# A change to a kernel

A Trainium2 kernel in raw Bass. Each change is traced through the code before it is run; then its result is given, and at the end why.

## The inputs

From the reference program:

~~~python
D_MODEL = 1024
BATCH = 1
SEQ = 256
DEPTH = 1
DEC_BATCH = 1
DEC_SEQ = 64
PAST_LEN = 512
CHUNK = 64
N_META = 16
H_R = 8
HEAD_R = 64
D_R = H_R * HEAD_R
LORA_W = 64
LORA_A = 64
LORA_G = 128
RWKV_IN = 3 * D_R + LORA_W + LORA_A + LORA_G
RWKV_SPLITS = (D_R, 2 * D_R, 3 * D_R, 3 * D_R + LORA_W, 3 * D_R + LORA_W + LORA_A)
LNX_EPS = 64e-5
H_F = 8
HEAD_F = 64
D_F = H_F * HEAD_F
FOX_IN = 3 * D_F + H_F
Q_BLOCK = 128
D_IN = RWKV_IN + FOX_IN
D_MIX = D_R + D_F
N_KEYS = 128
N_EXPERTS = N_KEYS * N_KEYS
PEER_HEADS = 8
PEER_TOPK = 16
D_KEY = 256
D_KEY_HALF = D_KEY // 2
PEER_BLOCK = 256
ALPHA = (2.0 * DEPTH) ** 0.25
BETA = (8.0 * DEPTH) ** -0.25
LN_EPS = 1e-5
kernel_name = 'rwkv7_fox_peer_streaming_step'
~~~

The reference program's inputs, by name, type and shape:

~~~text
x_prompt: float32 [1, 256, 1024]
x_sample: float32 [1, 64, 1024]
state_rwkv_shift: float32 [1, 1, 1, 1792]
state_rwkv_wkv: float32 [1, 1, 8, 64, 64]
cache_fox_k: float32 [1, 1, 512, 8, 64]
cache_fox_v: float32 [1, 1, 512, 8, 64]
cache_fox_logf: float32 [1, 1, 512, 8]
meta_tokens: float32 [16, 1024]
ln_in_g: float32 [1024]
ln_in_b: float32 [1024]
w_in: float32 [1, 1024, 3336]
rwkv_mix: float32 [1, 1792]
rwkv_w0: float32 [1, 512]
rwkv_w2: float32 [1, 64, 512]
rwkv_a0: float32 [1, 512]
rwkv_a2: float32 [1, 64, 512]
rwkv_g2: float32 [1, 128, 512]
rwkv_k_k: float32 [1, 512]
rwkv_k_a: float32 [1, 512]
rwkv_r_k: float32 [1, 8, 64]
rwkv_lnx_g: float32 [1, 512]
rwkv_lnx_b: float32 [1, 512]
fox_b_f: float32 [1, 8]
fox_norm_g: float32 [1, 512]
w_out: float32 [1, 1024, 1024]
ln1_g: float32 [1, 1024]
ln1_b: float32 [1, 1024]
peer_w_q: float32 [1, 1024, 2048]
peer_keys1: float32 [1, 128, 128]
peer_keys2: float32 [1, 128, 128]
peer_u: float32 [1, 16384, 1024]
peer_v: float32 [1, 16384, 1024]
ln2_g: float32 [1, 1024]
ln2_b: float32 [1, 1024]
~~~

## The kernel

This version passes the check below. Parts that the changes do not touch are left out, as marked.

~~~python
from contextlib import ExitStack
import numpy as np
import concourse.bass as bass
from concourse import mybir
ALU = mybir.AluOpType
ACT = mybir.ActivationFunctionType
AX_X = mybir.AxisListType.X
F32 = mybir.dt.float32
F32R = mybir.dt.float32r
U32 = mybir.dt.uint32
P = 128
D = 1024
KT = D // P
N_META, SEQ, DEC, PAST = 16, 256, 64, 512
TP = N_META + SEQ
T = TP + DEC
TQ = T - N_META
H, HD = 8, 64
NJ = H * HD // P
RW_TILES = 14
CH = 64
PADP = -(-TP // CH) * CH
TC = PADP + DEC
NG = TC // P
QB = 104
NVB = -(-TP // QB)
NQB = SEQ // P
KEYS = PAST + DEC
MEAN_BANK, VAR_BANK = 2, 3
NORM_ORDER = [list(range(KT)), list(range(KT)), [2, 3, 0, 1, 4, 5, 6, 7]]
KX = HD + 1
NK = 128
XQ = 4
PH = 8
ALPHA = 2.0 ** 0.25
LN_EPS = 1e-5
LNX_EPS = 64e-5
NEG = -1.0e30
NI = NK
RIT = 4
NGR = TQ // 4
GATED, PAIRED, GRID0 = 9, 10, 11
E0 = RIT * GRID0
OH_SLOTS = 8
LOW = -3.0e38
CDEC = -float(np.exp(-0.5))
COLS = {}
# ... lines 48 to 53 left out
NCOL = _n
V_ITEMS, K_ITEMS, Q_ITEMS = 4, NJ, NJ
RW_ORDER = [12, 13, 4, 5, 6, 7, 0, 1, 2, 3, 8, 9, 10, 11]
I_K = V_ITEMS
I_Q = I_K + K_ITEMS
I_RW = I_Q + Q_ITEMS
I_WO = I_RW + RW_TILES
I_WQ = I_WO + KT
N_ITEMS = I_WQ + 2 * PH
RAWS, HIS = 3, 2
POOL_ITEMS = [*range(I_RW + 1, I_RW + 10), I_WO, I_WO + 1, *range(I_WQ + 1, N_ITEMS)]
PROMPT_UNITS = [("p", h, b) for h in range(H) for b in range(NQB)]
UNITS = (PROMPT_UNITS[:10] + [("s", 0, 0), ("s", 1, 0)] + PROMPT_UNITS[10:13] + [("s", 2, 0), ("s", 3, 0)]
         + PROMPT_UNITS[13:])
NU = len(UNITS)
FILL = ["G0", "G1", "F0", "G2", "F1", "G3", "M0", "B0", "B1", "B2", "V0", "M1", "F2", "V1", "F3"]
def taken(f):
    act = FILL[f][0] in "GVF"
    return act, sum((x[0] in "GVF") == act for x in FILL[:f + 1])
def kind_of(f):
    return (FILL[f][0], int(FILL[f][1])) if 0 <= f < len(FILL) else ("", 0)
def hi_count(f):
    when = sorted((g + (1 if x[0] == "F" else 2), x[0] == "V", g) for g, x in enumerate(FILL) if x[0] in "VF")
    return [g for _, _, g in when].index(f) + 1
def chunk_tokens(g):
    a = max(P * g, N_META)
    if g < NG - 1:
        return [(a, a - N_META, P * g + P - a)]
    return [(a, a - N_META, TP - a), (PADP, TP - N_META, DEC)]
def unit_shape(u):
    kind, a, b = u
    if kind == "s":
        return P, KEYS, [(0, 64)] + [(64 + P * i, P) for i in range(4)]
    keys = N_META + P * b + P
    tiles = [(k0, min(QB, keys - k0)) for k0 in range(0, keys, QB)]
    return P, keys, tiles
def build(nc, xT, cols, wbig, wf, w2a2, g2, keysT, ckT, cv, clf, s0T, uT, vE,
          yT, wkvo, ko, vpo, vso, lfo, sho):
    ctx = ExitStack()
    with ctx:
        BASE, SBUF_END = 16512, 229368
        MAIN = P * T * 4
        TAIL = BASE + MAIN
        def at(name, shape, off, dt=F32):
            return nc.alloc_sbuf_tensor_at(name, list(shape), dt, offset=off)
        class Region:
            def __init__(self, start, end):
                self.pos, self.end = start, end
            def put(self, name, shape, dt=F32):
                n = int(np.prod(shape[1:])) * 4
                n = -(-n // 32) * 32
                t = at(name, shape, self.pos, dt)
                self.pos += n
                assert self.pos <= self.end, (name, self.pos - self.end)
                return t
        def sem(name):
            return ctx.enter_context(nc.semaphore(name))
# ... lines 111 to 139 left out
        W = at("W", [P, NI, TQ], BASE)
# ... lines 141 to 161 left out
        XF = last.put("XF", [P, KT, TQ])
        SQF = last.put("SQF", [P, KT, TQ])
        SDF = last.put("SDF", [P, TQ])
# ... lines 165 to 187 left out
        SD = m.put("SD", [P, T])
        DL = m.put("DL", [P, NJ, TC // CH])
# ... lines 190 to 197 left out
        pr = m.put("pr", [P, 2, KEYS])
        pt = m.put("pt", [P, 2, 5 * P])
        st = m.put("st", [P, 2, 4])
# ... lines 201 to 204 left out
        NR = g.put("NR", [P, 2, NJ, 2, CH])
        AK = g.put("AK", [P, 2, NJ, 2, CH])
        Tn = g.put("Tn", [P, 2, NJ, CH])
        TT = g.put("TT", [P, 2, NJ, CH])
        Xs = g.put("Xs", [P, 2, NJ, CH])
        Nm = g.put("Nm", [P, 2, NJ, CH])
        AX = g.put("AX", [P, H, P])
# ... lines 212 to 216 left out
        MT = g.put("MT", [P, 2, NJ, HD])
# ... lines 218 to 220 left out
        QT = at("QT", [P, 2 * PH, TQ], att_at)
# ... lines 222 to 229 left out
        AA = m.put("AA", [P, NJ, TC])
        Zs = at("Zs", [P, 2, NJ, HD], m.pos)
        pb = m.put("pb", [P, 3, TC + 1])
        BH = [m.put("BH0", [P, TC]), m.put("BH1", [P, TC]), at("BH2", [P, TC], w2s_at), at("BH3", [P, TC], ones8_at)]
# ... lines 234 to 236 left out
        FSQ = sq.put("FSQ", [P, NJ, TQ])
        GSQ = sq.put("GSQ", [P, NJ, P])
        GSD = sq.put("GSD", [P, NJ, P])
        r2 = Region(sq.end, SBUF_END)
        AR = r2.put("AR", [P, 2, NJ, TC])
        LS = r2.put("LS", [P, NJ, TC])
        PS = ctx.enter_context(nc.psum_tensor("PS", [P, 8, 512], F32))
# ... lines 244 to 254 left out
        s_sc, s_max, s_exp, s_norm, s_tr, s_tev, s_pv, s_oev = (
            sem(x) for x in ("s_sc", "s_max", "s_exp", "s_norm", "s_tr", "s_tev", "s_pv", "s_oev"))
        s_tanh, s_lora, s_loev = (sem(x) for x in ("s_tanh", "s_lora", "s_loev"))
        s_ls, s_d, s_lprev, s_dprev, s_kksq, s_n2, s_n2m, s_rn, s_kkrt, s_prep = (
            sem(x) for x in ("s_ls", "s_d", "s_lprev", "s_dprev", "s_kksq", "s_n2", "s_n2m", "s_rn", "s_kkrt", "s_prep"))
# ... lines 260 to 281 left out
        s_h1s, s_xf, s_wfh, s_wfl, s_nr = (sem(x) for x in ("s_h1s", "s_xf", "s_wfh", "s_wfl", "s_nr"))
        def col(name, k=0, n=1, rows=P):
            c = COLS[name] + k
            return colv[0:rows, c:c + n]
        def over(ap2, n):
            return ap2.unsqueeze(1).to_broadcast([ap2.shape[0], n, ap2.shape[1]])
        def along(ap2, n):
            return ap2.unsqueeze(2).to_broadcast([ap2.shape[0], ap2.shape[1], n])
        def flat(t3, a, n):
            return t3[:].rearrange("p x y -> p (x y)")[:, a:a + n]
        def head(h):
            return h // 2, HD * (h % 2)
        CHUNKS = (slice(0, CH), slice(CH, P))
        block = ctx.enter_context(nc.Block())
        @block.sync
        def _(sp):
# ... lines 298 to 306 left out
            def load(i):
                if i >= RAWS:
                    sp.wait_ge(s_item, i - RAWS + 1)
                sp.dma_start(raw[i % RAWS][:], wbig[i]).then_inc(s_raw[i % RAWS], 16)
# ... lines 311 to 321 left out
            def store(x):
                if x < NVB:
                    n = min(QB, TP - QB * x)
                    sp.dma_start(vpo[QB * x:QB * x + n, :], vp[0:n, x, :]).then_inc(s_out, 16)
                if x == NVB:
                    sp.dma_start(vso, vs[HD:P, 4, :]).then_inc(s_out, 16)
                if x == NVB + 1:
                    sp.wait_ge(s_pev, K_ITEMS)
                    sp.dma_start(ko, kx[0:HD, :, :]).then_inc(s_out, 16)
                if x == NVB + 2:
                    sp.wait_ge(s_logf, 1)
                    sp.dma_start(lfo, lf[:, 2, :]).then_inc(s_out, 16)
            for i in range(I_RW, I_WO):
# ... lines 335 to 345 left out
                if 4 <= i - I_RW < NVB + 7:
                    store(i - I_RW - 4)
            sp.wait_ge(s_shift, RW_TILES)
            sp.dma_start(sho, shs[:]).then_inc(s_out, 16)
            for i in range(I_WO, N_ITEMS):
# ... lines 351 to 388 left out
            def own(ins):
                n[0] += 1
                ins.then_inc(s_pool, 1)
                pool.wait_ge(s_pool, n[0])
            def select(t, pattern, op, base, cm, fill):
                own(nc.gpsimd.affine_select(out=t, in_=t, pattern=pattern, compare_op=op, fill=fill, base=base,
                                            channel_multiplier=cm))
# ... lines 396 to 428 left out
            def wlo_of(i):
                pool.wait_ge(s_whi, i + 1)
                nc.gpsimd.tensor_tensor(wlo[i % RAWS][:], raw[i % RAWS][:], whi[i % HIS][:].bitcast(F32),
                                        ALU.subtract).then_inc(s_wlo_pool, 1)
# ... lines 433 to 454 left out
            def lo(c, q):
                pool.wait_ge(s_hhi2, c + 1)
                cols_ = slice(256 * (q % 2), 256 * (q % 2) + 256)
                nc.gpsimd.tensor_tensor(hlo[q // 2 % 4][:, cols_], hraw[q // 2 % 4][:, cols_], hhiq[q % 4][:].bitcast(F32),
                                        ALU.subtract).then_inc(s_hlo2, 1)
# ... lines 460 to 483 left out
        def _(act):
            n = [0]
            def own(ins):
                n[0] += 1
                ins.then_inc(s_act, 1)
                act.wait_ge(s_act, n[0])
            def A(out, in_, f, **kw):
                return nc.scalar.activation(out, in_, f, **kw)
            def norm_squares(n, X, S):
                for j, k in enumerate(NORM_ORDER[n]):
                    act.wait_ge(s_xc, KT * n + j + 1)
                    A(S[:, k, :], X[:, k, :], ACT.Square).then_inc(s_sq, 1)
            def norm_root(n, sd):
                act.wait_ge(s_var, n + 1)
                A(sd, PS[:, VAR_BANK, 0:sd.shape[1]], ACT.Sqrt, bias=LN_EPS).then_inc(s_sd, 1)
            def whi_of(i):
                act.wait_ge(s_raw[i % RAWS], 16 * (i // RAWS + 1))
                if i >= HIS:
                    act.wait_ge(s_item, i - HIS + 1)
                A(whi[i % HIS][:], raw[i % RAWS][:], ACT.Copy).then_inc(s_whi, 1)
# ... lines 504 to 515 left out
                    A(dst[0:HD, 2 * j, :], b[0:HD, 0:n_t], ACT.Copy, scale=scale)
                    A(dst[0:HD, 2 * j + 1, :], b[HD:P, 0:n_t], ACT.Copy, scale=scale).then_inc(s_pev, 1)
                    return
                r = i - I_RW
                t = RW_ORDER[r]
                if r >= 3:
                    act.wait_ge(s_xm, r - 2)
                    act.wait_ge(s_shift, r - 2)
                s = pb[:, r % 3, :]
                A(s[:, 1:TP + 1], b[:, 0:TP], ACT.Copy)
                A(s[:, PADP + 1:TC + 1], b[:, TP:T], ACT.Copy).then_inc(s_pev, 1)
            def attention(s):
                if s < NU:
                    rows, keys, _ = unit_shape(UNITS[s])
                    act.wait_ge(s_max, s + 1)
                    if s >= 2:
                        act.wait_ge(s_tr, s - 1)
                    b = 2 if UNITS[s][0] == "s" else 2 + s % 2
                    A(pr[0:rows, s % 2, 0:keys], flat(PS, 512 * b, keys)[0:rows], ACT.Exp,
                      bias=st[0:rows, s % 2, 1:2], accum_out=st[0:rows, s % 2, 2:3]).then_inc(s_exp, 1)
                if 1 <= s <= NU:
                    u = s - 1
                    rows, _, tiles = unit_shape(UNITS[u])
                    act.wait_ge(s_tr, u + 1)
                    if u >= 2:
                        act.wait_ge(s_pv, u - 1)
                    b = 4 if UNITS[u][0] == "s" else 4 + u % 2
                    full = sum(w == QB for _, w in tiles)
                    parts = [(0, 1, 64), (1, 5, P)] if UNITS[u][0] == "s" else [(0, full, QB)] * (full > 0)
                    if UNITS[u][0] == "p" and full < len(tiles):
                        parts.append((full, full + 1, tiles[-1][1]))
                    for a, z, w in parts:
                        ins = A(pt[0:w, u % 2, P * a:P * z].rearrange("p (x r) -> p x r", r=P)[:, :, 0:rows],
                                flat(PS, 512 * b + P * a, P * (z - a))[0:w].rearrange("p (x r) -> p x r", r=P)[:, :, 0:rows],
                                ACT.Copy)
                    ins.then_inc(s_tev, 1)
                if 2 <= s < NU + 2:
                    u = s - 2
                    kind, a, qb = UNITS[u]
                    act.wait_ge(s_pv, u + 1)
                    if kind == "s":
                        A(oT[:, a, SEQ:TQ], PS[:, 6 + u % 2, 0:DEC], ACT.Copy).then_inc(s_oev, 1)
                    else:
                        rows = unit_shape(UNITS[u])[0]
                        j, o_ = head(a)
                        A(oT[o_:o_ + HD, j, P * qb:P * qb + rows], PS[o_:o_ + HD, 6 + u % 2, 0:rows],
                          ACT.Copy).then_inc(s_oev, 1)
            norm_squares(0, xin, SQ0)
            whi_of(0)
            norm_root(0, SD[:])
# ... lines 566 to 574 left out
            act.wait_ge(s_fz, 1)
            own(A(lf[:, 1, :], lf[:, 1, :], ACT.Exp, scale=-1.0))
            A(lf[:, 1, :], lf[:, 1, :], ACT.Ln, bias=1.0).then_inc(s_fe, 1)
            def channels(r):
                if r == 1:
                    act.wait_ge(s_xm, 1)
                    A(xm[0:HD, 12, :], xm[0:HD, 12, :], ACT.Tanh).then_inc(s_tanh, 1)
                if r == 2:
                    act.wait_ge(s_xm, 2)
                    A(xm[:, 13, :], xm[:, 13, :], ACT.Sigmoid).then_inc(s_tanh, 1)
                    for j in range(NJ):
                        act.wait_ge(s_lora, 2 * j + 1)
                        A(AR[:, 0, j, :], PS[:, 6, 0:TC], ACT.Sigmoid, bias=col("w0", j)).then_inc(s_loev, 1)
                        act.wait_ge(s_lora, 2 * j + 2)
                        A(AA[:, j, :], PS[:, 7, 0:TC], ACT.Sigmoid, bias=col("a0", j)).then_inc(s_loev, 1)
                if 3 <= r < 3 + NJ:
                    j = r - 3
                    act.wait_ge(s_xm, 2 + j + 1)
                    if j == 3:
                        act.wait_ge(s_logf, 2)
                    A(BH[j][:], xm[:, NJ + j, :], ACT.Square, scale=col("k_k", j)).then_inc(s_kksq, 1)
                if r == 4:
                    act.wait_ge(s_ls, 1)
                    A(AR[:, 1, :, :], LS[:], ACT.Exp, scale=CDEC).then_inc(s_d, 1)
                if r == 5:
                    act.wait_ge(s_lprev, 1)
                    A(AR[:, 0, :, :], AR[:, 0, :, :], ACT.Exp, scale=CDEC).then_inc(s_dprev, 1)
                if r == 6:
                    A(LS[:], LS[:], ACT.Exp, scale=-CDEC).then_inc(s_dprev, 1)
                if r == 7:
                    act.wait_ge(s_rn, NJ)
                    for j in range(NJ):
                        A(BH[j][:], BH[j][:], ACT.Sqrt).then_inc(s_kkrt, 1)
            for i in range(I_WO):
                if 2 <= i < I_WO - 1:
                    whi_of(i + 1)
                if i >= I_RW:
                    attention(2 * (i - I_RW))
                evacuate(i)
                if i >= I_RW:
                    attention(2 * (i - I_RW) + 1)
                    channels(i - I_RW)
            for s in range(2 * RW_TILES, NU + 2):
                attention(s)
            def fill(f):
                kind, x = kind_of(f - 1)
                if kind == "M":
                    act.wait_ge(s_fill_dve, taken(f - 1)[1])
                    A(GSQ[:], AR[:, 0, :, P * x:P * x + P], ACT.Square).then_inc(s_gsq, 1)
                if kind == "F":
                    act.wait_ge(s_fn, x + 1)
                    A(MXh[:, x, :], oT[:, x, :], ACT.Copy).then_inc(s_mxh, 1)
                kind, x = kind_of(f - 2)
                if kind == "V":
                    act.wait_ge(s_gy, x + 1)
                    (a, z, w), = chunk_tokens(x)
                    A(MXh[:, NJ:KT, z:z + w], AR[:, 0, :, a:a + w], ACT.Copy).then_inc(s_mxh, 1)
                kind, x = kind_of(f)
                if kind and kind in "GVF":
                    act.wait_ge(s_fill, f + 1)
                    b = PS[:, 6 + f % 2, :]
                if kind == "G":
                    A(xm[:, NJ + x, :], b[:, 0:TC], ACT.Copy).then_inc(s_fill_act, 1)
                if kind == "V":
                    A(GSD[:].rearrange("p j t -> p (j t)"), b, ACT.Sqrt, bias=LNX_EPS).then_inc(s_fill_act, 1)
                if kind == "F":
                    A(FSQ[:, x, :], b[:, 0:TQ], ACT.Sqrt, bias=1e-6).then_inc(s_fill_act, 1)
            act.wait_ge(s_oev, NU)
            act.wait_ge(s_out, 16 * (NVB + 4))
            for gi in range(NG):
                for k, dst in enumerate((AX, bN, kN, vN)):
                    act.wait_ge(s_nat, 4 * gi + k + 1)
                    if k == 0 and gi:
                        act.wait_ge(s_ya, gi)
                    src = PS[:, 6 + k % 2, :].rearrange("p (h c) -> p h c", c=HD)
# ... lines 650 to 670 left out
                A(AR[:, 0, :, P * gi:P * gi + P].rearrange("p j (c t) -> p j c t", c=2),
                  PS[:, 2:4, 0:NJ * CH].rearrange("p c (j t) -> p j c t", t=CH), ACT.Copy).then_inc(s_yaev, 1)
            fill(len(FILL))
            whi_of(I_WO)
            whi_of(I_WO + 1)
            act.wait_ge(s_gc, 1)
            A(GSQ[:], AR[:, 0, :, P * (NG - 1):TC], ACT.Square).then_inc(s_gsq, 1)
            act.wait_ge(s_fill, len(FILL) + 2)
            A(GSD[:].rearrange("p j t -> p (j t)"), PS[:, 7, :], ACT.Sqrt, bias=LNX_EPS).then_inc(s_fill_act, 1)
            act.wait_ge(s_gy, NG)
            for a, z, w in chunk_tokens(NG - 1):
# ... lines 682 to 691 left out
            def quarter(c, q, load):
                if q % 2 == 0:
                    act.wait_ge(s_hraw[q // 2 % 4], load)
                if not isinstance(c, int) or c >= 4:
                    act.wait_ge(s_up_mm, c - 3)
                A(hhiq[q % 4][:], hraw[q // 2 % 4][:, 256 * (q % 2):256 * (q % 2) + 256], ACT.Copy).then_inc(s_hhi2, 1)
            def query(q):
                act.wait_ge(s_item, I_WQ + q + 1)
                A(QT[:, q, :], PS[:, (I_WQ + q) % 2, 0:TQ], ACT.Copy).then_inc(s_qev, 1)
            def score(h):
                act.wait_ge(s_scp, h + 1)
                A(scores[:, h].rearrange("p u s k -> p (u s k)"), flat(PS, 512 * (2 + 2 * (h % 3)), 6 * NK),
                  ACT.Copy).then_inc(s_scev, 1)
# ... lines 705 to 715 left out
            def gelu(e, slot, direct):
                act.wait_ge(s_up_mm, e * 4 + 4)
                up_ = PS[:, slot % 4, 0:TQ]
                A(W[:, bass.ds(e, 1), :].rearrange("p a t -> p (a t)") if direct else up_, up_, ACT.Gelu).then_inc(s_gelu, 1)
            act.wait_ge(s_out, 16 * (NVB + 6))
            act.wait_ge(s_rconst, 1)
            def up_rest(k, direct=(True,) * RIT, blank=False):
                for e in range(RIT):
                    for x in range(4 if e or not isinstance(k, int) or k else 0):
                        quarter(k * 16 + (4 * e + x), 4 * e + x, k * 32 + 16 * (e // 2 + 1))
                    if blank:
                        A(W[:, bass.ds(k * RIT + (E0 - RIT + e), 1), :].rearrange("p a t -> p (a t)"),
                          unit[:].to_broadcast([P, TQ]), ACT.Copy).then_inc(s_blank, 1)
                    if e or not isinstance(k, int) or k:
                        gelu(k * 4 + (e - 1), e - 1, direct[e])
# ... lines 731 to 733 left out
            act.wait_ge(s_gexp, 1)
            A(best[:], best[:], ACT.Exp).then_inc(s_gate, 1)
            with act.Fori(GATED, GRID0) as k:
                up_rest(k)
# ... lines 738 to 740 left out
            def down_w(e, s):
                A(Wh[s][:], W[:, bass.ds(e, 1), :].rearrange("p a t -> p (a t)"), ACT.Copy).then_inc(s_wh, 1)
            def down_first(b):
                act.wait_ge(s_vfirst[b], 16)
                A(hhv[b][:], vraw0[b][:], ACT.Copy).then_inc(s_vhi, 1)
            def down_v(b, s, load):
                slot = 2 - 2 * s + b
                act.wait_ge(s_vraw[slot], load)
                A(hhv[2 * s + b][:], hraw[slot][:], ACT.Copy).then_inc(s_vhi, 1)
            def down(e, s, load):
                act.wait_ge(s_down, e * 2 - 2)
                down_w(e, s)
                for b in range(2):
                    act.wait_ge(s_down, e * 2 + (b - 3))
                    down_v(b, s, load)
# ... lines 756 to 777 left out
            for j in range(KT):
                act.wait_ge(s_nr, 2 * KT + j + 1)
                A(XF[:, j, :], XF[:, j, :], ACT.Identity, bias=col("ln2_b", j), scale=col("ln2_g", j)).then_inc(s_yf, 1)
        @block.tensor
        def _(pe):
            mm = nc.tensor.matmul
            def mean_part(n, j, X, c1):
                ins = mm(PS[:, MEAN_BANK, 0:X.shape[2]], c1[:], X[:, NORM_ORDER[n][j], :], start=(j == 0), stop=(j == KT - 1))
                if j == KT - 1:
                    ins.then_inc(s_mean, 1)
            def variance(n, S, c1):
                for j, k in enumerate(NORM_ORDER[n]):
                    pe.wait_ge(s_sq, KT * n + j + 1)
                    ins = mm(PS[:, VAR_BANK, 0:S.shape[2]], c1[:], S[:, k, :], start=(j == 0), stop=(j == KT - 1))
                ins.then_inc(s_var, 1)
            def three(out, whi_, wlo_, xhi, xlo, start, stop):
                mm(out, whi_, xhi, start=start, stop=False)
                mm(out, whi_, xlo, start=False, stop=False)
                return mm(out, wlo_, xhi, start=False, stop=stop)
            def hold(bank, n):
                for _ in range(n):
                    mm(PS[:, bank, 0:P], ones[:], ones[:], start=True, stop=True)
# ... lines 800 to 805 left out
            def forget_logits():
                pe.wait_ge(s_wfl, 1)
                pe.wait_ge(s_hlo, KT)
                for k in range(KT):
                    w = slice(H * k, H * k + H)
                    ins = three(PS[0:H, 2, 0:T], wfh[:, w], wfl[:, w], hTh[:, k, :], hTl[:, k, :], k == 0, k == KT - 1)
                ins.then_inc(s_f, 1)
            def split(i):
                pool_did = sum(x <= i for x in POOL_ITEMS)
                if i in POOL_ITEMS:
                    pe.wait_ge(s_wlo_pool, pool_did)
                else:
                    pe.wait_ge(s_wlo, i + 1 - pool_did)
            def item(i, xh, xl, ready=None, between=None, ks=range(KT)):
                if ks[0] == 0:
                    split(i)
                w, v = whi[i % HIS], wlo[i % RAWS]
                for k in ks:
                    if ready is not None:
                        pe.wait_ge(ready, k + 1)
                    if k == KT // 2 and between is not None:
                        between()
                    ins = three(PS[:, i % 2, 0:xh.shape[2]], w[:, P * k:P * k + P], v[:, P * k:P * k + P], xh[:, k, :], xl[:, k, :],
                                k == 0, k == KT - 1)
                if ks[-1] == KT - 1:
                    ins.then_inc(s_item, 1)
            def scores_of(s):
                kind, a, qb = UNITS[s]
                rows, keys, tiles = unit_shape(UNITS[s])
                solo = s == 0 or "s" in (kind, UNITS[s - 1][0])
                if s:
                    pe.wait_ge(s_exp, s if solo else s - 1) if (solo or s >= 2) else None
                if kind == "p":
                    out = PS[0:rows, 2 + s % 2, :]
                    mm(out[:, 0:keys], qx[:, a, P * qb:P * qb + rows], kx[:, a, 0:keys], start=True, stop=False)
                    mm(out[:, N_META + P * qb:keys], ident[0:rows, 0:rows], amask[0:rows, 0:rows], start=False,
                       stop=True).then_inc(s_sc, 1)
                    return
                pe.wait_ge(s_cache, 80)
                for e in range(2):
                    h, o_ = 2 * a + e, HD * e
                    mm(PS[o_:o_ + HD, 2, :], qx[:, h, SEQ:TQ], ckx[:, h, :], start=True, stop=True)
                    mm(PS[o_:o_ + HD, 3, 0:DEC], qx[:, h, SEQ:TQ], kx[:, h, TP:T], start=True, stop=False)
                    ins = mm(PS[o_:o_ + HD, 3, 0:DEC], ident[0:HD, 0:HD], amask[0:HD, 0:HD], start=False, stop=True)
                ins.then_inc(s_sc, 1)
            def transposes_of(u):
                kind = UNITS[u][0]
                rows, _, tiles = unit_shape(UNITS[u])
                pe.wait_ge(s_norm, u + 1)
                if u:
                    solo = "s" in (kind, UNITS[u - 1][0])
                    if solo or u >= 2:
                        pe.wait_ge(s_tev, u if solo else u - 1)
                b = 4 if kind == "s" else 4 + u % 2
                for i, (k0, w) in enumerate(tiles):
                    ins = nc.tensor.transpose(flat(PS, 512 * b + P * i, rows)[0:w], pr[0:rows, u % 2, k0:k0 + w],
                                              ident[0:rows, 0:rows])
                ins.then_inc(s_tr, 1)
            def values_of(u):
                kind, a, qb = UNITS[u]
                rows, _, tiles = unit_shape(UNITS[u])
                pe.wait_ge(s_tev, u + 1)
                if u >= 2:
                    pe.wait_ge(s_oev, u - 1)
                if u == 4:
                    pe.wait_ge(s_loev, 8)
                if u >= 7 and u % 2 and (u - 7) // 2 < NJ:
                    pe.wait_ge(s_n2m, (u - 7) // 2 + 1)
                for e in range(2 if kind == "s" else 1):
                    h = 2 * a + e if kind == "s" else a
                    o_ = head(h)[1]
                    q0, qn = (HD * e, DEC) if kind == "s" else (0, rows)
                    for i, (k0, w) in enumerate(tiles):
                        v = (vs if kind == "s" else vp)[0:w, i, HD * h:HD * h + HD]
                        ins = mm(PS[o_:o_ + HD, 6 + u % 2, 0:qn], v, pt[0:w, u % 2, P * i + q0:P * i + q0 + qn],
                                 start=(i == 0), stop=(i == len(tiles) - 1))
                ins.then_inc(s_pv, 1)
            def attention(s):
                if s < NU:
                    scores_of(s)
                if 1 <= s <= NU:
                    transposes_of(s - 1)
                if 2 <= s < NU + 2:
                    values_of(s - 2)
            V0 = [QB * b for b in range(NVB)]
            assert V0[-1] == T - P
            for i in range(V_ITEMS):
                split(i)
                for kk in range(2):
                    k = 2 * i + kk
                    pe.wait_ge(s_hlo, k + 1)
                    for b, t0 in enumerate(V0):
                        w, v = whi[i % HIS][:, 512 * kk:512 * kk + 512], wlo[i % RAWS][:, 512 * kk:512 * kk + 512]
                        ins = three(PS[:, 4 + b, :], hTh[:, k, t0:t0 + P], hTl[:, k, t0:t0 + P], w, v,
                                    k == 0, k == KT - 1)
                ins.then_inc(s_item, 1)
                if i == 0:
                    forget_logits()
            def channels(r):
                if r == 2:
                    pe.wait_ge(s_tanh, 1)
                    pe.wait_ge(s_oev, 2 * r)
                    for j in range(NJ):
                        if j:
                            pe.wait_ge(s_loev, 2 * j - 1)
                        mm(PS[:, 6, 0:TC], w2s[0:HD, P * j:P * j + P], xm[0:HD, 12, :], start=True,
                           stop=True).then_inc(s_lora, 1)
                        if j:
                            pe.wait_ge(s_loev, 2 * j)
                        mm(PS[:, 7, 0:TC], w2s[HD:P, P * j:P * j + P], xm[HD:P, 12, :], start=True,
                           stop=True).then_inc(s_lora, 1)
            def within(r):
                if 4 <= r < 4 + NJ:
                    j = r - 4
                    pe.wait_ge(s_kksq, j + 1)
                    pe.wait_ge(s_oev, 2 * r - 2)
                    mm(PS[:, 7, 0:TC], blk[:], BH[j][:], start=True, stop=True).then_inc(s_n2, 1)
                attention(2 * r)
            for i in range(I_K, I_WO):
                if i - I_K >= 2:
                    pe.wait_ge(s_pev, i - I_K - 1)
                r = i - I_RW
                if i == I_K:
                    hold(7, 2)
                if i == I_K + 1:
                    hold(7, 13)
                if i == I_RW:
                    hold(7, 10)
                if r < 0:
                    t0 = N_META if i >= I_Q else 0
                    item(i, hTh[:, :, t0:T], hTl[:, :, t0:T])
                    continue
                if r == 0:
                    item(i, hTh, hTl)
                    pe.wait_ge(s_negc, 48 * H)
                    pe.wait_ge(s_vev, 4)
                    pe.wait_ge(s_pev, K_ITEMS + Q_ITEMS)
                    attention(0)
                else:
                    item(i, hTh, hTl, between=lambda: within(r))
                attention(2 * r + 1)
                channels(r)
            for s in range(2 * RW_TILES, NU + 2):
                attention(s)
            def fill(f):
                if f >= 2:
                    by_act, n = taken(f - 2)
                    pe.wait_ge(s_fill_act if by_act else s_fill_dve, n)
                kind, x = kind_of(f)
                b = PS[:, 6 + f % 2, :]
                if kind == "G":
                    pe.wait_ge(s_tanh, 2)
                    ins = mm(b[:, 0:TC], g2s[:, P * x:P * x + P], xm[:, 13, :], start=True, stop=True)
                if kind == "B":
                    ins = mm(b, blk[:], xm[:, 0:NJ, :].rearrange("p j t -> p (j t)")[:, 512 * x:512 * x + 512], start=True,
                             stop=True)
                if kind == "M":
                    pe.wait_ge(s_yev, 2 * x + 2)
                    ins = mm(b.rearrange("p (j t) -> p j t", j=NJ), blk[:], AR[:, 0, :, P * x:P * x + P], start=True, stop=True)
                if kind == "V":
                    pe.wait_ge(s_gsq, x + 1)
                    ins = mm(b, blk[:], GSQ[:].rearrange("p j t -> p (j t)"), start=True, stop=True)
                if kind == "F":
                    pe.wait_ge(s_osq, 1)
                    ins = mm(b[:, 0:TQ], blk[:], FSQ[:, x, :], start=True, stop=True)
                ins.then_inc(s_fill, 1)
            pe.wait_ge(s_oev, NU)
            hold(5, 30)
            for gi in range(NG):
                tok = slice(P * gi, P * gi + P)
                def natural(k, src):
                    if k == 0:
                        pe.wait_ge(s_prep, 1)
                    if k == 3:
                        pe.wait_ge(s_xm, RW_TILES)
                    if k < 2 and gi:
                        by_act, n = taken(5 * gi - 2 + (5 * gi + k) % 2)
                        pe.wait_ge(s_fill_act if by_act else s_fill_dve, n)
# ... lines 984 to 1004 left out
                def transpose_start(hf):
                    pe.wait_ge(s_tt, 2 * gi + hf + 1)
                    for j in range(NJ):
                        for r in CHUNKS:
                            ins = mm(PS[r, 4 + hf, CH * j:CH * j + CH], TT[r, hf, j, :], eye2[r, :], start=True, stop=True)
                    ins.then_inc(s_tn, 1)
# ... lines 1011 to 1095 left out
            FOX, RWKV = range(0, NJ), range(NJ, KT)
# ... lines 1097 to 1117 left out
            def scores_of_head(h):
                pe.wait_ge(s_qev, 2 * h + 2)
                if h >= 3:
                    pe.wait_ge(s_scev, h - 2)
                for u, t0 in enumerate((0, P, TQ - P)):
                    for x in range(2):
                        out = flat(PS, 512 * (2 + 2 * (h % 3)) + (2 * u + x) * NK, NK)
                        ins = mm(out, QT[:, 2 * h + x, t0:t0 + P], kst[:, x, :], start=True, stop=True)
                ins.then_inc(s_scp, 1)
# ... lines 1127 to 1133 left out
            scores_of_head(PH - 1)
            def up(e, slot, group=None, scaled=False):
                for x in range(4):
                    pe.wait_ge(s_hlo2, e * 4 + (x + 1))
# ... lines 1138 to 1183 left out
            def down(e, s, start, stop):
                pe.wait_ge(s_wl, e + 1)
                for b in range(2):
                    pe.wait_ge(s_vlo, e * 2 + (b + 1))
                    for kk in range(4):
                        if start and b == 0:
                            pe.wait_ge(s_gm, NI - E0 - 3 + kk)
                        lo_ = vlo0[b] if start else hlo[2 - 2 * s + b]
                        ins = three(PS[:, 4 * b + kk, 0:TQ], hhv[2 * s + b][:, P * kk:P * kk + P], lo_[:, P * kk:P * kk + P],
                                    Wh[s][:], Wl[s][:], start, stop)
                    ins.then_inc(s_down, 1)
# ... lines 1195 to 1209 left out
        def _(dve):
            v = nc.vector
            n = [0]
            def own(ins):
                n[0] += 1
                ins.then_inc(s_dve, 1)
                dve.wait_ge(s_dve, n[0])
            def tt(out, a, b, op):
                return v.tensor_tensor(out, a, b, op)
            def norm_center(n, X):
                dve.wait_ge(s_mean, n + 1)
                for k in NORM_ORDER[n]:
                    tt(X[:, k, :], X[:, k, :], PS[:, MEAN_BANK, 0:X.shape[2]], ALU.subtract).then_inc(s_xc, 1)
            def norm_apply(n, X, out, sd, g_, b_, lo=None):
                dve.wait_ge(s_sd, n + 1)
                own(v.reciprocal(sd, sd))
# ... lines 1226 to 1238 left out
            def wlo_of(i):
                dve.wait_ge(s_whi, i + 1)
                tt(wlo[i % RAWS][:], raw[i % RAWS][:], whi[i % HIS][:].bitcast(F32), ALU.subtract).then_inc(s_wlo, 1)
# ... lines 1242 to 1249 left out
            own(v.tensor_scalar(lf[:, 0, :], PS[0:H, 2, 0:T], col("b_f", rows=H), None, ALU.add))
            v.scalar_tensor_tensor(lf[:, 1, :], lf[:, 0, :], -1.0, lf[:, 0, :], ALU.mult, ALU.max).then_inc(s_fz, 1)
            wlo_of(2)
            dve.wait_ge(s_fe, 1)
            v.scalar_tensor_tensor(lf[:, 2, :], lf[:, 0, :], 0.0, lf[:, 1, :], ALU.min, ALU.subtract).then_inc(s_logf, 1)
            def maxima(u):
                rows, keys, _ = unit_shape(UNITS[u])
                dve.wait_ge(s_sc, u + 1)
                b = 2 if UNITS[u][0] == "s" else 2 + u % 2
                v.reduce_max(st[0:rows, u % 2, 1:2], flat(PS, 512 * b, keys)[0:rows], AX_X, negate=True).then_inc(s_max, 1)
            def probabilities(u):
                rows, keys, _ = unit_shape(UNITS[u])
                dve.wait_ge(s_exp, u + 1)
                own(v.reciprocal(st[0:rows, u % 2, 3:4], st[0:rows, u % 2, 2:3]))
                v.tensor_scalar(pr[0:rows, u % 2, 0:keys], pr[0:rows, u % 2, 0:keys], st[0:rows, u % 2, 3:4], None,
                                ALU.mult).then_inc(s_norm, 1)
            r_, k_, v_ = (xm[:, NJ * x:NJ * x + NJ, :] for x in range(3))
            def channels(h):
                if h == 6:
                    dve.wait_ge(s_loev, 8)
                    own(v.memset(AR[:, 0, :, TP:PADP], 0.0))
                    for j in range(NJ):
                        ins = v.tensor_tensor_scan(LS[:, j, :], keep[:], AR[:, 0, j, :], 0.0, ALU.mult, ALU.add)
                    ins.then_inc(s_ls, 1)
                if h == 7:
                    dve.wait_ge(s_ls, 1)
                    tt(AR[:, 0, :, :], LS[:], AR[:, 0, :, :], ALU.subtract).then_inc(s_lprev, 1)
                if h in range(7, 15, 2):
                    j = (h - 7) // 2
                    dve.wait_ge(s_n2, j + 1)
                    v.tensor_scalar(BH[j][:], PS[:, 7, 0:TC], float(HD), 1e-24, ALU.mult, ALU.max).then_inc(s_n2m, 1)
                if h in range(8, 16, 2):
                    j = (h - 8) // 2
                    dve.wait_ge(s_n2m, j + 1)
                    v.reciprocal(BH[j][:], BH[j][:]).then_inc(s_rn, 1)
                if h == 13:
                    for j in range(NJ):
                        ins = v.tensor_scalar(v_[:, j, :], AA[:, j, :], 1.0, col("k_a", j), ALU.subtract, ALU.mult)
                    own(ins)
                if h == 15:
                    dve.wait_ge(s_kkrt, NJ)
                    for j in range(NJ):
                        ins = v.scalar_tensor_tensor(BH[j][:], k_[:, j, :], col("k_k", j), BH[j][:], ALU.mult, ALU.mult)
                    own(ins)
                if h == 16:
                    own(v.scalar_tensor_tensor(k_, v_, 1.0, k_, ALU.add, ALU.mult))
                if h == 17:
                    dve.wait_ge(s_dprev, 2)
                    for j in range(NJ):
                        ins = v.scalar_tensor_tensor(AR[:, 0, j, :], BH[j][:], -1.0, AR[:, 0, j, :], ALU.mult, ALU.mult)
                    own(ins)
                if h == 20:
                    dve.wait_ge(s_d, 1)
                    own(v.tensor_copy(DL[:], AR[:, 1, :, CH - 1:TC:CH]))
                    own(tt(AR[:, 1, :, :], AR[:, 1, :, :], r_, ALU.mult))
                if h == 18:
                    for j in range(NJ):
                        ins = tt(BH[j][:], BH[j][:], AA[:, j, :], ALU.mult)
                    own(ins)
                if h == 19:
                    for j in range(NJ):
                        ins = tt(BH[j][:], BH[j][:], LS[:, j, :], ALU.mult)
                    own(ins)
                if h == 21:
                    for j in range(NJ):
                        ins = v.scalar_tensor_tensor(r_[:, j, :], r_[:, j, :], col("r_k", j), k_[:, j, :], ALU.mult, ALU.mult)
                    own(ins)
                if h == 22:
                    tt(LS[:], k_, LS[:], ALU.mult).then_inc(s_prep, 1)
            for i in range(I_WO):
                if 2 <= i < I_RW:
                    wlo_of(i + 1)
                if i == V_ITEMS - 1:
                    dve.wait_ge(s_logf, 1)
                    dve.wait_ge(s_const, 1)
                    dve.wait_ge(s_clf, 16)
                    own(v.tensor_copy(lfs[:, 0, PAST:KEYS], lf[:, 2, TP:T]))
                    v.tensor_tensor_scan(lf[:, 3, 0:TP], ones8[:, 0:TP], lf[:, 2, 0:TP], 0.0, ALU.mult, ALU.add)
                    v.tensor_tensor_scan(lfs[:, 1, :], ones8[:], lfs[:, 0, :], 0.0, ALU.mult, ALU.add).then_inc(s_logf, 1)
                if i >= I_RW:
                    r = i - I_RW
                    t = RW_ORDER[r]
                    if 2 * r < NU:
                        maxima(2 * r)
                    if 2 * r < NU:
                        probabilities(2 * r)
                    channels(2 * r - 1)
                    if i + 1 < I_WO and i + 1 > I_RW and i + 1 not in POOL_ITEMS:
                        wlo_of(i + 1)
                    if 2 * r + 1 < NU:
                        maxima(2 * r + 1)
                    dve.wait_ge(s_pev, i - I_K + 1)
                    dve.wait_ge(s_state, r + 1)
                    s = pb[:, r % 3, :]
                    own(tt(xm[:, t, :], s[:, 0:TC], s[:, 1:TC + 1], ALU.subtract))
                    own(v.scalar_tensor_tensor(xm[:, t, :], xm[:, t, :], col("mix", t), s[:, 1:TC + 1], ALU.mult, ALU.add))
                    v.memset(xm[:, t, TP:PADP], 0.0).then_inc(s_xm, 1)
                    if 2 * r + 1 < NU:
                        probabilities(2 * r + 1)
                    dve.wait_ge(s_xm, r + 1)
                    channels(2 * r)
            dve.wait_ge(s_prep, 1)
            dve.wait_ge(s_pv, NU)
            dve.wait_ge(s_oev, NU)
            dve.wait_ge(s_out, 16 * (NVB + 4))
            def head_norm(x, finish):
                for a, _, w in chunk_tokens(x):
                    t = slice(a, a + w)
                    y = AR[:, 0, :, t]
                    if not finish:
                        ins = v.reciprocal(GSD[:, :, a - P * x:a - P * x + w], GSD[:, :, a - P * x:a - P * x + w])
                        continue
# ... lines 1362 to 1369 left out
            def trailing(x):
                for a, z, w in chunk_tokens(x):
                    ins = tt(MXl[:, NJ:KT, z:z + w], AR[:, 0, :, a:a + w], MXh[:, NJ:KT, z:z + w].bitcast(F32), ALU.subtract)
                ins.then_inc(s_mxl, 1)
            def fill(f):
                kind, x = kind_of(f)
                if kind:
                    dve.wait_ge(s_fill, f + 1)
                b = PS[:, 6 + f % 2, :]
                if kind == "B":
                    c = slice(512 * x, 512 * x + 512)
                    v.scalar_tensor_tensor(AA[:].rearrange("p j t -> p (j t)")[:, c], b, float(HD),
                                           v_.rearrange("p j t -> p (j t)")[:, c], ALU.mult, ALU.mult).then_inc(s_fill_dve, 1)
                if kind == "M":
                    y = AR[:, 0, :, P * x:P * x + P]
                    tt(y, y, b.rearrange("p (j t) -> p j t", j=NJ), ALU.subtract).then_inc(s_fill_dve, 1)
                if kind == "V":
                    dve.wait_ge(s_fill_act, taken(f)[1])
                    own(head_norm(x, False))
                if kind == "F":
                    dve.wait_ge(s_fill_act, taken(f)[1])
                    own(v.reciprocal(FSQ[:, x, :], FSQ[:, x, :]))
                    own(tt(oT[:, x, :], oT[:, x, :], FSQ[:, x, :], ALU.mult))
                    v.tensor_scalar(oT[:, x, :], oT[:, x, :], col("fnorm", x), None, ALU.mult).then_inc(s_fn, 1)
                kind, x = kind_of(f - 1)
                if kind == "V":
                    dve.wait_ge(s_fill_dve, taken(FILL.index("B2"))[1])
                    head_norm(x, True).then_inc(s_gy, 1)
                if kind == "F":
                    dve.wait_ge(s_fn, x + 1)
                    dve.wait_ge(s_mxh, hi_count(f - 1))
                    tt(MXl[:, x, :], oT[:, x, :], MXh[:, x, :].bitcast(F32), ALU.subtract).then_inc(s_mxl, 1)
                kind, x = kind_of(f - 2)
                if kind == "V":
                    dve.wait_ge(s_gy, x + 1)
                    dve.wait_ge(s_mxh, hi_count(f - 2))
                    trailing(x)
            for gi in range(NG):
                def masked(hf, x, dst):
                    dve.wait_ge(s_A, 2 * gi + x + 1)
                    tt(dst[:, hf].rearrange("p j x t -> p j (x t)"), PS[:, 2 * hf + x, :].rearrange("p (j c) -> p j c", j=NJ),
                       over(causal[:], NJ), ALU.mult).then_inc(s_Aev, 1)
# ... lines 1412 to 1458 left out
            fill(len(FILL))
            dve.wait_ge(s_fill, len(FILL) + 1)
            y = AR[:, 0, :, P * (NG - 1):TC]
            tt(y, y, PS[:, 6, :].rearrange("p (j t) -> p j t", j=NJ), ALU.subtract).then_inc(s_gc, 1)
            dve.wait_ge(s_gc, 1)
            dve.wait_ge(s_fill_act, taken(len(FILL) - 1)[1] + 1)
            own(head_norm(NG - 1, False))
            head_norm(NG - 1, True).then_inc(s_gy, 1)
# ... lines 1467 to 1485 left out
            def step(ins):
                n_rt[0] += 1
                ins.then_inc(s_rt, 1)
                return n_rt[0]
            def after(count):
                dve.wait_ge(s_rt, count)
# ... lines 1492 to 1506 left out
                def half(c):
                    return scores[:, h, c % 3, c // 3, :]
# ... lines 1509 to 1565 left out
            def one_hots(i, slot, xs):
                for x in xs:
                    t = bass.ds(i * 4 + x, 1)
                    o_ = (4 * slot + x) % OH_SLOTS
                    v.tensor_scalar(oh[:, o_, 0, :], iotak[:], pair1[:, t], None, ALU.is_equal)
                    ins = v.tensor_scalar(oh[:, o_, 1, :], iotak[:], pair2[:, t], pairg[:, t], ALU.is_equal, ALU.mult)
                if x == 3:
                    ins.then_inc(s_oh, 1)
            def weigh(i, slot, gelus):
                dve.wait_ge(s_grid, i + 1)
                if gelus is not None:
                    dve.wait_ge(s_gm, gelus)
                w = W[:, :, bass.ds(i * 4, 4)]
                tt(w, PS[:, 4 + slot % 4, :].rearrange("p (t e) -> p e t", e=NI), w, ALU.mult).then_inc(s_w, 1)
            def gelu_row(r, slot, groups):
                dve.wait_ge(s_gelu, r + (E0 + 1))
                dve.wait_ge(s_w, groups)
                w = W[:, bass.ds(r + E0, 1), :].rearrange("p a t -> p (a t)")
                tt(w, PS[:, slot % 4, 0:TQ], w, ALU.mult).then_inc(s_gm, 1)
# ... lines 1585 to 1615 left out
            def down_w(e, s):
                dve.wait_ge(s_wh, e + 1)
                tt(Wl[s][:], W[:, bass.ds(e, 1), :].rearrange("p a t -> p (a t)"), Wh[s][:].bitcast(F32),
                   ALU.subtract).then_inc(s_wl, 1)
            def down_v(e, b, s, dst, src):
                dve.wait_ge(s_vhi, e * 2 + (b + 1))
                tt(dst[:], src[:], hhv[2 * s + b][:].bitcast(F32), ALU.subtract).then_inc(s_vlo, 1)
            def down(e, s):
                down_w(e, s)
                for b in range(2):
                    down_v(e, b, s, hlo[2 - 2 * s + b], hraw[2 - 2 * s + b])
# ... lines 1627 to 1648 left out
def kernel(**inputs):
# ... lines 1650 to 1652 left out
    DR = H * HD
    RW = RW_TILES * P
    def tile(w, c):
        return w[:, c:c + P].reshape(KT, P, P).transpose(1, 0, 2).reshape(P, D)
# ... lines 1657 to 1691 left out
    for name, arr in ins.items():
        arrays[f"in_{name}"] = np.ascontiguousarray(arr)
        args.append(nc.dram_tensor(f"in_{name}", arr.shape, mybir.dt.from_np(arr.dtype), kind="ExternalInput").ap())
    for name, shape in outs.items():
        args.append(nc.dram_tensor(f"out_{name}", shape, F32, kind="ExternalOutput").ap())
# ... lines 1697 to 1711 left out
~~~

## The check

Each version is built for the chip and then run in the instruction-level simulator with its race detector on. The run must end, and the outputs must be finite and agree with the reference within bounds. A version can fail by a data race, a semaphore race, a deadlock, NaN or inf, wrong values, a read of memory that it has not written, or a refusal by the build. The simulator fills memory that was never written with NaN and refuses most reads of bytes that still belong to an earlier tile.

## Change 1, to the kernel above

~~~diff
--- before.py
+++ after.py
@@ -63,9 +63,14 @@
 RAWS, HIS = 3, 2
 POOL_ITEMS = [*range(I_RW + 1, I_RW + 10), I_WO, I_WO + 1, *range(I_WQ + 1, N_ITEMS)]
 PROMPT_UNITS = [("p", h, b) for h in range(H) for b in range(NQB)]
-UNITS = (PROMPT_UNITS[:10] + [("s", 0, 0), ("s", 1, 0)] + PROMPT_UNITS[10:13] + [("s", 2, 0), ("s", 3, 0)]
-         + PROMPT_UNITS[13:])
+SLOTS = (PROMPT_UNITS[:10] + [None, ("s", 0, 0), None, ("s", 1, 0), None] + PROMPT_UNITS[10:13]
+         + [None, ("s", 2, 0), None, ("s", 3, 0), None] + PROMPT_UNITS[13:])
+UNITS = [u for u in SLOTS if u is not None]
 NU = len(UNITS)
+def unit_in(s):
+    if 0 <= s < len(SLOTS) and SLOTS[s] is not None:
+        return sum(u is not None for u in SLOTS[:s])
+    return None
 FILL = ["G0", "G1", "F0", "G2", "F1", "G3", "M0", "B0", "B1", "B2", "V0", "M1", "F2", "V1", "F3"]
 def taken(f):
     act = FILL[f][0] in "GVF"
@@ -525,16 +530,17 @@
                 A(s[:, 1:TP + 1], b[:, 0:TP], ACT.Copy)
                 A(s[:, PADP + 1:TC + 1], b[:, TP:T], ACT.Copy).then_inc(s_pev, 1)
             def attention(s):
-                if s < NU:
-                    rows, keys, _ = unit_shape(UNITS[s])
-                    act.wait_ge(s_max, s + 1)
-                    if s >= 2:
-                        act.wait_ge(s_tr, s - 1)
-                    b = 2 if UNITS[s][0] == "s" else 2 + s % 2
-                    A(pr[0:rows, s % 2, 0:keys], flat(PS, 512 * b, keys)[0:rows], ACT.Exp,
-                      bias=st[0:rows, s % 2, 1:2], accum_out=st[0:rows, s % 2, 2:3]).then_inc(s_exp, 1)
-                if 1 <= s <= NU:
-                    u = s - 1
+                u = unit_in(s)
+                if u is not None:
+                    rows, keys, _ = unit_shape(UNITS[u])
+                    act.wait_ge(s_max, u + 1)
+                    if u >= 2:
+                        act.wait_ge(s_tr, u - 1)
+                    b = 2 if UNITS[u][0] == "s" else 2 + u % 2
+                    A(pr[0:rows, u % 2, 0:keys], flat(PS, 512 * b, keys)[0:rows], ACT.Exp,
+                      bias=st[0:rows, u % 2, 1:2], accum_out=st[0:rows, u % 2, 2:3]).then_inc(s_exp, 1)
+                u = unit_in(s - 1)
+                if u is not None:
                     rows, _, tiles = unit_shape(UNITS[u])
                     act.wait_ge(s_tr, u + 1)
                     if u >= 2:
@@ -549,8 +555,8 @@
                                 flat(PS, 512 * b + P * a, P * (z - a))[0:w].rearrange("p (x r) -> p x r", r=P)[:, :, 0:rows],
                                 ACT.Copy)
                     ins.then_inc(s_tev, 1)
-                if 2 <= s < NU + 2:
-                    u = s - 2
+                u = unit_in(s - 2)
+                if u is not None:
                     kind, a, qb = UNITS[u]
                     act.wait_ge(s_pv, u + 1)
                     if kind == "s":
@@ -614,7 +620,7 @@
                 if i >= I_RW:
                     attention(2 * (i - I_RW) + 1)
                     channels(i - I_RW)
-            for s in range(2 * RW_TILES, NU + 2):
+            for s in range(2 * RW_TILES, len(SLOTS) + 2):
                 attention(s)
             def fill(f):
                 kind, x = kind_of(f - 1)
@@ -881,12 +887,9 @@
                                  start=(i == 0), stop=(i == len(tiles) - 1))
                 ins.then_inc(s_pv, 1)
             def attention(s):
-                if s < NU:
-                    scores_of(s)
-                if 1 <= s <= NU:
-                    transposes_of(s - 1)
-                if 2 <= s < NU + 2:
-                    values_of(s - 2)
+                for of, u in ((scores_of, unit_in(s)), (transposes_of, unit_in(s - 1)), (values_of, unit_in(s - 2))):
+                    if u is not None:
+                        of(u)
             V0 = [QB * b for b in range(NVB)]
             assert V0[-1] == T - P
             for i in range(V_ITEMS):
@@ -945,7 +948,7 @@
                     item(i, hTh, hTl, between=lambda: within(r))
                 attention(2 * r + 1)
                 channels(r)
-            for s in range(2 * RW_TILES, NU + 2):
+            for s in range(2 * RW_TILES, len(SLOTS) + 2):
                 attention(s)
             def fill(f):
                 if f >= 2:
@@ -1329,23 +1332,23 @@
                 if i >= I_RW:
                     r = i - I_RW
                     t = RW_ORDER[r]
-                    if 2 * r < NU:
-                        maxima(2 * r)
-                    if 2 * r < NU:
-                        probabilities(2 * r)
+                    if unit_in(2 * r) is not None:
+                        maxima(unit_in(2 * r))
+                    if unit_in(2 * r) is not None:
+                        probabilities(unit_in(2 * r))
                     channels(2 * r - 1)
                     if i + 1 < I_WO and i + 1 > I_RW and i + 1 not in POOL_ITEMS:
                         wlo_of(i + 1)
-                    if 2 * r + 1 < NU:
-                        maxima(2 * r + 1)
+                    if unit_in(2 * r + 1) is not None:
+                        maxima(unit_in(2 * r + 1))
                     dve.wait_ge(s_pev, i - I_K + 1)
                     dve.wait_ge(s_state, r + 1)
                     s = pb[:, r % 3, :]
                     own(tt(xm[:, t, :], s[:, 0:TC], s[:, 1:TC + 1], ALU.subtract))
                     own(v.scalar_tensor_tensor(xm[:, t, :], xm[:, t, :], col("mix", t), s[:, 1:TC + 1], ALU.mult, ALU.add))
                     v.memset(xm[:, t, TP:PADP], 0.0).then_inc(s_xm, 1)
-                    if 2 * r + 1 < NU:
-                        probabilities(2 * r + 1)
+                    if unit_in(2 * r + 1) is not None:
+                        probabilities(unit_in(2 * r + 1))
                     dve.wait_ge(s_xm, r + 1)
                     channels(2 * r)
             dve.wait_ge(s_prep, 1)
~~~

### Trace

1. Hunks in order.
   - Hunk 1: `UNITS` is now derived from a new list `SLOTS` containing `None` gaps, and `unit_in(s)` maps a slot to a unit index or `None`.
   - Hunk 2: ACT `attention` finds its unit through `unit_in(s)` and `unit_in(s-1)`. As a whole `attention` touches `pr`, `st`, `pt`, `oT`, PSUM banks 2 to 7, and `s_max`, `s_exp`, `s_tr`, `s_tev`, `s_pv`, `s_oev`.
   - Hunk 3: the same for the end of ACT's `attention`, through `unit_in(s-2)`.
   - Hunk 4: ACT tail range becomes `range(28, len(SLOTS) + 2)`.
   - Hunk 5: PE `attention` dispatches `scores_of`, `transposes_of` and `values_of` by slot.
   - Hunk 6: PE tail range.
   - Hunk 7: DVE `maxima` and `probabilities` by slot.
   - No buffer, shape or bank expression inside the three stages changes, except that they are keyed by u instead of s.

2. The slot table by hand. `PROMPT_UNITS` has 8 × 2 = 16 entries. `SLOTS` has 10 + 5 + 3 + 5 + 3 = 26 entries.
   - Slots 0 to 9 are units 0 to 9, and slot 10 is empty.
   - Slot 11 is unit 10 (`"s"`), slot 12 is empty, slot 13 is unit 11 (`"s"`), and slot 14 is empty.
   - Slots 15 to 17 are units 12 to 14, and slot 18 is empty.
   - Slot 19 is unit 15, slot 20 is empty, slot 21 is unit 16, and slot 22 is empty.
   - Slots 23 to 25 are units 17 to 19.
   
   NU = 20 as before, and the order of `UNITS` is the same as before.

3. Does every unit get its three stages? The loop over r = 0..13 calls `attention(0)` to `attention(27)`. The values of slot 25 fall at s = 27. The tail range is `range(28, 28)`, which is empty, and nothing is missing. On DVE, r reaches 13, so slots 0 to 27 are offered and `unit_in` returns `None` beyond 25. Later `dve.wait_ge(s_oev, NU)` can still count to 20. This part closes.

4. Are the stage-to-stage waits still keyed correctly? ACT has `act.wait_ge(s_max, u + 1)` and `act.wait_ge(s_tr, u - 1)`, and PE's `scores_of` takes a unit index. For unit 10 (slot 11) `solo` holds, so PE waits `s_exp >= 10`. ACT gives that increment for unit 9 in its `attention(9)`, earlier in its stream. For unit 11 (slot 13), `scores_of` waits `s_exp >= 11`. Unit 10's exponential is in ACT's `attention(11)`, which depends only on PE's scores from `attention(11)`. Gaps only give these chains more distance, so they close.

5. Other waits of PE are keyed by r, not by u, and were written when slot and unit were the same number. First, `channels(2)` has `pe.wait_ge(s_oev, 2 * r)`, that is 4. By then `attention(5)` has issued the values of slots 0 to 3, which are units 0 to 3. Four increments can arrive.

6. Next, `within(r)` for r = 4..7:
   `pe.wait_ge(s_oev, 2 * r - 2)` followed by `mm(PS[:, 7, 0:TC], blk[:], BH[j][:], start=True, stop=True).then_inc(s_n2, 1)` and then `attention(2 * r)`.
   Which values has PE issued before each of these? The latest prior call is `attention(2r - 1)`, which issues the values of slot 2r - 3.
   - r = 4: slot 5, so 6 units issued; the wait asks for 6.
   - r = 5: slot 7, so 8 units issued; the wait asks for 8.
   - r = 6: slot 9, so 10 units issued; the wait asks for 10.
   - r = 7: slot 11, which is unit 10. Slot 10 was empty, so 11 units are issued; the wait asks for 12.

7. Can the twelfth `s_oev` increment arrive some other way? ACT increments `s_oev` once per unit, in the branch for `unit_in(s - 2)`, after `act.wait_ge(s_pv, u + 1)`. The twelfth is for unit 11 and needs `s_pv >= 12`. PE raises `s_pv` only at the end of `values_of(u)`, `ins.then_inc(s_pv, 1)`. Unit 11 is in slot 13, whose values come in PE's `attention(15)`. That call is after `item` for r = 7, inside which `within(7)` runs by `between=lambda: within(r)` at `k == KT // 2`. So PE, stopped in `within(7)`, holds back the instruction that its own wait needs. In the former numbering `attention(13)` issued the values of unit 11, so the count was 12 and the wait could be met.

8. Could a printed line elsewhere increment `s_oev`? The only printed increments are the two branches in ACT's `attention`, and the later waits `s_oev, NU` on PE, ACT and DVE fit exactly one per unit. Some lines are left out, but none of the printed ones would supply the twelfth.

9. Does PE reach r = 7? For odd units `values_of` asks `s_n2m`: unit 7 at s = 9 asks for 1 and unit 9 at s = 11 asks for 2. DVE's `channels(7)` at r = 4 and `channels(9)` at r = 5 supply these from `s_n2` 1 and 2, which PE raised in `within(4)` and `within(5)`. `s_loev >= 8` for unit 4 comes from ACT's `channels(2)`, unchanged. `s_kksq` for j = 3 comes from ACT `channels(6)`, which needs `s_xm >= 6` and `s_logf >= 2`, both earlier. The body of `evacuate` is partly left out, and it is not touched. So PE arrives at `within(7)` with its other inputs available.

10. What do the others do then? ACT's `attention(14)` wants `s_tr >= 12` for unit 11, whose transposes are in PE's `attention(14)`, just behind the stopped wait. ACT therefore stands there too. DVE, at r = 7, wants `s_n2 >= 4` in `channels(13)`, and the matmul raising it is directly behind the same wait. Nothing left can move.

11. Remaining places, briefly. With the wait of `within(7)` set aside, units 11 and 13 ask for `s_n2m` 3 and 4 at s = 15 and s = 18, after DVE `channels(11)` and `channels(13)`; these would be in time. Buffers `pr`, `pt`, `st` keep u-parity on all engines, so the producers and consumers agree on addresses. No NaN source or out-of-bounds index appears, as `unit_in` returns `None` outside 0..25.

12. Weighing: the stall in step 6 does not depend on timing, since 11 is the most `s_oev` can hold while PE stands at a wait for 12. No earlier wait or conflict among the printed lines comes before it. The forecast is that the run stops with PE, ACT and DVE waiting on each other in the seventh RWKV round.

Verdict before the run: it deadlocks (chance of passing: 2 in 100).

### Result

The version deadlocked.

~~~text
DeadlockException: Deadlock detected!
simulate(): machine quiescent with 15 timeline(s) still parked — deadlock:
  Core 0: ACT waits for PE, PE waits for ACT.
  The program has branches, so an instruction said to be still to come may never run.
  Core 0: ACT is stuck at I-1193 (EventSemaphore, just before kernel.py:496): s_tr (Sem143) is 11 and must be >= 12. PE I-3146 (Matmult, kernel.py:867) would add 1, but comes 6 instructions after I-3139, where PE is stuck; 8 more instructions would add to it.
  Core 0: PE is stuck at I-3139 (Matmult, kernel.py:925): s_oev (Sem146) is 11 and must be >= 12. ACT I-1205 (Activation, kernel.py:496) would add 1, but comes 8 instructions after I-1193, where ACT is stuck; 8 more instructions would add to it.
  Core 
~~~

## Trying a fix

Step 6 found it: PE I-3139 needs `s_oev` 12 but holds 11; ACT I-1193 needs `s_tr` 12. The message is cut. A repair must count slots before `within(7)`, await the previous bank 7 read there, and make unit 11 await `s_n2m` 4, not 3.

~~~diff
--- before.py
+++ after.py
@@ -876,6 +876,6 @@
                 if u == 4:
                     pe.wait_ge(s_loev, 8)
-                if u >= 7 and u % 2 and (u - 7) // 2 < NJ:
-                    pe.wait_ge(s_n2m, (u - 7) // 2 + 1)
+                if u >= 7 and u % 2:
+                    pe.wait_ge(s_n2m, min(SLOTS.index(UNITS[u]) // 2 - 2, NJ))
                 for e in range(2 if kind == "s" else 1):
                     h = 2 * a + e if kind == "s" else a
@@ -922,5 +922,7 @@
                     j = r - 4
                     pe.wait_ge(s_kksq, j + 1)
-                    pe.wait_ge(s_oev, 2 * r - 2)
+                    pe.wait_ge(s_oev, sum(x is not None for x in SLOTS[:2 * r - 2]))
+                    if j:
+                        pe.wait_ge(s_n2m, j)
                     mm(PS[:, 7, 0:TC], blk[:], BH[j][:], start=True, stop=True).then_inc(s_n2, 1)
                 attention(2 * r)
~~~

The four `s_oev` counts become 6, 8, 10 and 11, all already issued. Slot 10's gap removed the value product that separated the third and fourth norm products in bank 7; the new `s_n2m` wait restores that order. Units 7, 9 and 11 ask for 1, 2 and 4, and DVE's `channels(13)` can supply the fourth. The main risk is a left-out wait keyed to the old slot numbering. Chance of passing: 87 in 100.

The patched version passed the check.

The run bears out the recounted `s_oev` thresholds. That unit 11 needs a count of 4 rests on the code, since neither edit was tested alone, and the patched version was not run on a chip. It cures the fault and keeps the gaps. The added `pe.wait_ge(s_n2m, j)` is redundant, so the repair did not need it: for `j` of 1 and 2, PE has already waited for the same counts at units 7 and 9. "the new `s_n2m` wait restores that order" is false: ACT's eleventh `s_oev` follows its wait for `s_max` 12, which DVE raises after `channels(11)`.

## Why change 1 failed

The rule comes from the code: a PE wait cannot ask for an increment that depends on work behind it in PE's own stream. Before the change slot equalled unit, so `2 * r - 2` was exactly the number of units whose values had been issued.

A second hazard, which no run showed, concerns bank 7: a matmul may overwrite it only after DVE has read the latest norm product there. In the failing version unit 11 asks `s_n2m` for 3, although its values in `attention(15)` come after the fourth norm product of `within(7)`. Before the change they came in `attention(13)`, after the third product and before the fourth, so 3 was the right count.

A chip would hang too: the semaphore waits are unsatisfiable.

The trace in hindsight. The forecast of a deadlock was right, by the right cause; steps 6 and 7 decided it. The printed part of the message ends before any DVE entry, so DVE's stand in step 10 rests on the code. Step 12 has PE, ACT and DVE "waiting on each other", but the message names only ACT and PE as waiting for each other. By the code DVE waits for PE.

Step 11, "these would be in time", holds for counts 3 and 4 being reached, but unit 11's count of 3 does not protect bank 7 after the fourth norm matmul. The patched version asks for 4. Step 12 says "the seventh RWKV round": r starts at 0, so r = 7 is the eighth.

Step 4 says that unit 10's exponential "depends only on PE's scores from `attention(11)`". It also waits for DVE's `s_max` 11 and for `s_tr` 9, both of which can be met, so the conclusion stands. Step 9 leans on a partly omitted `evacuate`; the result settles that PE reached r = 7.

To carry over. When gaps are put into a software pipeline's unit list, recompute every semaphore threshold still written in loop rounds or unit parity, for increments issued ahead of the wait and for the shared PSUM bank's latest writer.
